# Adaptive-norm block: windowed attention, gated spatial MLP and output projection

A Trainium2 kernel in Tile, and a series of changes to it. Each change is traced through the code, then its result is given.

The kernel works on 32 blocks of 128 rows in three phases: attention over neighbouring blocks, a gated MLP that mixes the positions within each block, four blocks at a time, and an output projection built from seven half-size products for each pair of blocks. TensorE multiplies float32 values that were split into a high and a low part, while VectorE, ScalarE and GpSimd do the splits, norms and gates, and DMAs from the sync and scalar queues move the data. Intermediate rows pass through the DRAM tiles `yT`, and the scaled output weights with their sums pass through the DRAM tiles `wB`. SBUF and PSUM tiles take turns on the slots of their tags, and the scheduler derives the waits from the recorded reads and writes of each tile. Some instructions are also held in code order by `tc.keep_in_program_order`.

## The inputs

The reference program's inputs, by name, type and shape:

~~~text
x: float32 [1, 4096, 1024]
c: float32 [1, 1024]
w_ada: float32 [1, 1024, 3072]
b_ada: float32 [1, 3072]
norm_gain: float32 [1, 1024]
w_in: float32 [1, 1024, 2816]
q_gain: float32 [1, 64]
k_gain: float32 [1, 64]
sink: float32 [1, 8]
w_s: float32 [1, 8, 128, 128]
b_s: float32 [1, 8, 128]
w_out: float32 [1, 1024, 1024]
~~~

## The kernel

This version passes the check below. Parts that the changes do not touch are left out, as marked.

~~~python
import math
from contextlib import ExitStack
import concourse.bass as bass
import concourse.tile as tile
from concourse import mybir
from concourse.masks import make_identity
F32 = mybir.dt.float32
F32R = mybir.dt.float32r
AF = mybir.ActivationFunctionType
ALU = mybir.AluOpType
AX = mybir.AxisListType
PSUM = bass.MemoryType.PSUM
DRAM = bass.MemoryType.DRAM
P = 128
S = 4096
D = 1024
KC = D // P
NB = S // P
NH = 8
NKV = 2
QPK = NH // NKV
HD = 64
NG = 8
DA = NH * HD
DKV = NKV * HD
DG = NG * HD
C1 = 2 * DA + 2 * DKV
C2 = 3 * DG
EPS = 1e-6
MASKED = -1e34
TUNE = dict(pin0=4, pin1=4, pinx=1, pinb=1, sqb=2, gfb=3, pk=3, pq=0, pg=0, bg0=4, vm=[[], ["v0", "v1", "g0", "g1",
# ... lines 32 to 35 left out
def body(tc, x, xT, c, cT, w_adaT, b_adaT, w_gate, b_gate, ngT, w_in, q_gain, k_gain, sink, wsT, bsT, w_out, out):
    nc = tc.nc
    V, A, G, T = nc.vector, nc.scalar, nc.gpsimd, nc.tensor
    ctx = ExitStack()
    const = ctx.enter_context(tc.tile_pool(name="const", bufs=1))
    dram = ctx.enter_context(tc.tile_pool(name="dram", bufs=1, space=DRAM))
    yT = [[dram.tile([P, 4, P], F32, name=f"yT{b}_{h}") for h in range(2)] for b in range(NB)]
    wB = {m: dram.tile([P, KC // 2, 512], F32, name=f"wB_{m}") for m in ("B11", "T2", "T3", "T1", "B21", "B22", "T4")}
    chained = [False]
    def pe(ins):
        if chained[0]:
            tc.keep_in_program_order(ins)
    def mm(ps, lhsT, rhs, start, stop):
        pe(T.matmul(ps, lhsT, rhs, start=start, stop=stop))
    def tr(ps, src):
        pe(T.transpose(ps, src, ident))
    def flat(t):
        return t.rearrange("p a b -> p (a b)")
    ident = const.tile([P, P], F32, name="ident")
    ones = const.tile([P, P], F32, name="ones")
    mhalf = const.tile([P, 16], F32, name="mhalf")
    rstd = const.tile([P, NB], F32, name="rstd")
    gcol = const.tile([P, KC], F32, name="gcol")
    shift = const.tile([P, KC], F32, name="shift")
    scol = const.tile([P, KC], F32, name="scol")
    scolg = const.tile([P, KC], F32, name="scolg")
    bada = const.tile([P, 2, KC], F32, name="bada")
    ng = const.tile([P, KC], F32, name="ng")
    bias2 = const.tile([P, C2], F32, name="bias2")
    def rsqrt_mean(dst, src, n, width):
        V.tensor_scalar(dst, src, 1.0 / n, EPS, ALU.mult, ALU.add)
        G.tensor_tensor(dst, dst, mhalf[:, :width], ALU.pow)
    def proj_ops(ps, n, xh, xl, wh, wl, c0, first=True, last=True):
        def one(k, j):
            l, r = ((xh, wh), (xh, wl), (xl, wh))[j]
            mm(ps[:, :n], l[k] if isinstance(l, list) else l[:, k], r[k][:, c0 : c0 + n], first and k == 0 and j == 0, last and k == KC - 1 and j == 2)
        return [[(lambda k=k, j=j: one(k, j)) for j in range(3)] for k in range(KC)]
    def split_x(pool, xr, b, eng, bufs=2, pin=False):
        xh = pool.tile([P, KC, P], F32R, tag="xh", name=f"xh{b}", bufs=bufs)
        xl = pool.tile([P, KC, P], F32R, tag="xl", name=f"xl{b}", bufs=bufs)
        A.copy(xh, xr)
        ins = eng.tensor_tensor(xl, xr, xh.bitcast(F32), ALU.subtract)
        if pin:
            tc.keep_in_program_order(ins)
        return xh, xl
    def load_xT(pool, b, bufs=2, tail=False):
        t = pool.tile([P, KC, P], F32, tag="xraw", name=f"xraw{b}" + "v" * tail, bufs=bufs)
        nc.sync.dma_start(t, xT[b])
        return t
    ps_mm, ps_s, ps_t, ps_o = (
        ctx.enter_context(tc.tile_pool(name=f"ps_{t}", bufs=2, space=PSUM)) for t in ("mm", "s", "t", "o")
    )
    turn = [0]
    def bank(kinds, name):
        t = kinds[turn[0] % len(kinds)]
        turn[0] += 1
        pool = {"m": ps_mm, "s": ps_s, "t": ps_t, "o": ps_o}[t]
        return pool.tile([P, 512], F32, tag="mm" if t == "m" else t, name=name)
    p1 = ExitStack()
    base = ctx.enter_context(tc.tile_pool(name="base", bufs=1))
    right = ExitStack()
    wr = right.enter_context(tc.tile_pool(name="w1", bufs=1, side="right"))
    CA = DA + 2 * DKV
    w1h, w1l, wgh, wgl = [], [], [], []
    for k in range(KC):
        w1h.append(wr.tile([P, CA], F32R, name=f"w1h{k}"))
        w1l.append(wr.tile([P, CA], F32R, name=f"w1l{k}"))
    for k in range(KC):
        wgh.append(base.tile([P, DA], F32R, tag=f"h{k}", name=f"wgh{k}"))
        wgl.append(base.tile([P, DA], F32R, tag=f"l{k}", name=f"wgl{k}"))
    bias1 = base.tile([P, C1], F32, tag="bias1", name="bias1")
    ap = base
    cp = p1.enter_context(tc.tile_pool(name="c1", bufs=1))
    negd = cp.tile([P, 3, 3, P], F32, name="negd")
    pow2 = cp.tile([P, NH + NKV], F32, name="pow2")
    kgain = cp.tile([P, HD], F32, name="kgain")
    nsink = cp.tile([P, NH], F32, name="nsink")
    sinkb = cp.tile([P, NH], F32, name="sinkb")
    kT = [[cp.tile([P, 3, P], F32R, name=f"kT{j}_{i}") for i in range(2)] for j in range(NKV)]
# ... lines 115 to 117 left out
    NS = 3
    LAG = 3
    def load1(b):
        d = blk.setdefault(b, {})
        d["xr"] = load_xT(ap, b)
        load_tok(b)
    def load_tok(b, pool=None):
        d = blk[b]
        xt = (pool or ap).tile([P, D], F32, tag="xtok", name=f"xtok{b}", bufs=1)
        ins = nc.sync.dma_start(xt, x[b * P : (b + 1) * P])
        if b >= NS and TUNE["pinx"]:
            tc.keep_in_program_order(ins)
        d["xt"] = xt
    def stats1(b):
        xt = blk[b]["xt"]
        A.activation(xt, xt, AF.Square, accum_out=rstd[:, b : b + 1])
        rsqrt_mean(rstd[:, b : b + 1], rstd[:, b : b + 1], D, 1)
    def split1(b):
        blk[b]["xh"], blk[b]["xl"] = split_x(ap, blk[b]["xr"], b, G, pin=TUNE["pin0"] <= b <= TUNE["pin1"])
    def post(b, n, ps):
        {"k": post_kv, "q": post_q, "g": post_g}[n](b, ps)
    def main1(b, n, ps, done):
        w, wh, wl, c0, cost = {
            "k": (2 * DKV, w1h, w1l, DA, 109),
            "q": (DA, w1h, w1l, 0, 216),
            "g": (DA, wgh, wgl, 0, 216),
        }[n]
        fs = [f for kk in proj_ops(ps, w, blk[b]["xh"], blk[b]["xl"], wh, wl, c0) for f in kk]
        if done:
            last = fs[-1]
            fs[-1] = lambda: (last(), done(b, n, ps))
        return [(cost, f) for f in fs]
    def mains1(i):
# ... lines 151 to 160 left out
        for b, n in parts:
            if n == "f":
                ops += main_f(b)
            else:
                ps = ps_mm.tile([P, 512], F32, tag="mm", name=f"p{n}{b}")
                ops += main1(b, n, ps, post)
        return ops
    NC = 4
# ... lines 169 to 172 left out
    def load_v(b):
        if b < NC:
            raws2[b] = load_xT(base, b, tail=True)
    def split_v(b):
        while n_split["x"] < NC and (n_split["x"] < 2 or last_use[n_split["x"] - 2] < b):
            n = n_split["x"]
            xs[n] = split_x(base, raws2[n], f"{n}v", G)
            n_split["x"] += 1
            load_v(n + 2)
    def split_wf(n, upto):
        while n_split[n] < min(upto, KC // 2):
            n_split[n] += 1
            split_w2(n, n_split[n] - 1)
    def evac_v(b, ps):
        vfs[b] = vr.tile([P, NG, HD], F32, tag="vf", name=f"vf{b}", bufs=NC)
        V.scalar_tensor_tensor(flat(vfs[b]), ps, rstd[:, b : b + 1], bias2[:, DG : 2 * DG], ALU.mult, ALU.add)
    def evac_g(b, ps):
        if b < 2:
            gfs[b] = base.tile([P, DG], F32, tag="bgw", name=f"gfm{b}", bufs=2)
        else:
            if b == 2:
                t = base.tile([P, D], F32, tag="xtok", name="gfm23", bufs=1)
                gfs[2], gfs[3] = t[:, :DG], t[:, DG:]
        V.scalar_tensor_tensor(gfs[b], ps, rstd[:, b : b + 1], bias2[:, 2 * DG :], ALU.mult, ALU.add)
    def norm_v(b, sq):
        vf = vfs[b]
        A.activation(sq, vf, AF.Square)
        ss = base.tile([P, NG], F32, tag="ssv", name=f"ssv{b}", bufs=4)
        V.tensor_reduce(ss, sq, axis=AX.X, op=ALU.add)
        rsqrt_mean(ss, ss, HD, NG)
        V.tensor_mul(vf, vf, ss.unsqueeze(2).to_broadcast([P, NG, HD]))
    def fill_norm(b):
        if not sqs:
            sqs.append(base.tile([P, C1], F32, tag="bias1", name="sqs"))
        norm_v(b, sqs[0][:, (b % 2) * DG : (b % 2 + 1) * DG].rearrange("p (g d) -> p g d", g=NG))
    def main_f(f):
        n, b = f[0], int(f[1])
        ps = ps_mm.tile([P, 512], F32, tag="mm", name=f"p{n}2_{b}")
        box = {}
        def start():
            split_v(fill.index(f))
            split_wf(n, KC)
            box["f"] = [q for kk in proj_ops(ps, DG, *xs[b], *w2[n], 0) for q in kk]
        def end():
            if n == "v":
                evac_v(b, ps)
                if TUNE["vn"]:
                    fill_norm(b)
            else:
                evac_g(b, ps)
            split_v(fill.index(f) + 1)
        ops = [(0, start)] + [(216, lambda n=n: box["f"][n]()) for n in range(3 * KC)]
        return ops + [(0, end)]
    with tc.tile_pool(name="start", bufs=1) as st:
        scb = st.tile([P, D], F32, name="scb")
        qgain = st.tile([P, HD], F32, name="qgain")
# ... lines 229 to 241 left out
        def ada_col(part, k, dst):
            w = st.tile([P, D], F32, tag="wada", name=f"wada{part}_{k}", bufs=4)
            r0 = part * D + k * P
            nc.sync.dma_start(w, w_adaT[r0 : r0 + P])
            V.tensor_tensor_reduce(w, w, scb, 1.0, 0.0, ALU.mult, ALU.add, dst[:, k : k + 1])
        pss = {}
        for p, t, names in ((ps_mm, "mm", ("pkk",)), (ps_s, "s", ("q0", "q1")), (ps_t, "t", ("g0", "g1")), (ps_o, "o", ("pk2", "q2"))):
            for n in names:
                pss[n] = p.tile([P, 512], F32, tag=t, name=f"start_{n}")
# ... lines 251 to 255 left out
        def start_x(b):
# ... lines 257 to 259 left out
            else:
                xh, xl = [], []
                for i in range(2):
                    t = [base.tile([P, KC // 2, P], (F32, F32R, F32R)[j], tag=("ph", "ph", "pl")[j], name=f"x2{i}{j}", bufs=4)
# ... lines 264 to 275 left out
        def masks():
            tmp = st.tile([P, D], F32, tag="xtok", name="tmp", bufs=1)
# ... lines 278 to 291 left out
        def bias_step(k):
            ada_col(0, k, shift)
            sk, (raw, rawg) = shift[:, k : k + 1], raws[k]
            V.tensor_add(sk, sk, bada[:, 0, k : k + 1])
            if k == 0:
                V.tensor_scalar_mul(bias1[:, :CA], raw, sk)
                A.activation(bias1[:, CA:], rawg, AF.Copy, scale=sk)
            else:
                V.scalar_tensor_tensor(bias1[:, :CA], raw, sk, bias1[:, :CA], ALU.mult, ALU.add)
                t = base.tile([P, 2, DA], F32, tag="qT", name=f"tb{k}", bufs=2)[:, 0]
                A.activation(t, rawg, AF.Copy, scale=sk)
                G.tensor_tensor(bias1[:, CA:], bias1[:, CA:], t, ALU.add)
        xr0 = None
        def scale_step(k):
# ... lines 306 to 309 left out
            raw = st.tile([P, CA], F32, tag="raw", name=f"w1raw{k}", bufs=4)
            tag, bufs = ("th", 1) if k % 4 == 3 else ("gf", 3)
            rawg = base.tile([P, DA], F32, tag=tag, name=f"wgraw{k}", bufs=bufs)
# ... lines 313 to 322 left out
        for k in range(KC):
# ... lines 324 to 327 left out
            t = base.tile([P, DA], F32, tag="qf", name=f"tg{k}", bufs=2)
# ... lines 329 to 359 left out
    hq = p1.enter_context(tc.tile_pool(name="q1", bufs=1, reuse_waits="tile"))
    hp = p1.enter_context(tc.tile_pool(name="h1", bufs=2, reuse_waits="tile"))
    def alloc_qk(b):
        d = blk[b]
        if "ss" not in d:
            d["ss"] = hp.tile([P, NH + NKV], F32, tag="ss", name=f"ss{b}")
            d["sq"] = hq.tile([P, NH + NKV, HD], F32, tag="sq", name=f"sq{b}", bufs=TUNE["sqb"])
    def post_kv(b, pk):
# ... lines 368 to 370 left out
        kvf = hq.tile([P, 2, NKV, HD], F32, tag="kvf", name=f"kvf{b}", bufs=2)
# ... lines 372 to 377 left out
        vs = hp.tile([P, NKV, 2, HD], F32R, tag="vs", name=f"vs{b}", bufs=5)
# ... lines 379 to 386 left out
    def post_q(b, pq):
        d = blk[b]
        rs = rstd[:, b : b + 1]
        qf = base.tile([P, NH, HD], F32, tag="qf", name=f"qf{b}", bufs=2)
        V.scalar_tensor_tensor(flat(qf), pq, rs, bias1[:, :DA], ALU.mult, ALU.add)
        d["q"] = qf
        alloc_qk(b)
        A.activation(d["sq"][:, :NH], qf, AF.Square)
        d["done"] = d.get("done", 0) + 1
        if d["done"] == 2:
            norm_qk(b)
    def rnorm(b, c0, c1):
        sq, ss = blk[b]["sq"][:, c0:c1], blk[b]["ss"][:, c0:c1]
        V.tensor_reduce(ss, sq, axis=AX.X, op=ALU.add)
        rsqrt_mean(ss, ss, HD, c1 - c0)
        if c0 == 0:
            V.tensor_mul(ss, ss, pow2[:, c0:c1])
    def norm_qk(b):
        d = blk[b]
        if b >= TUNE["ksplit"]:
            rnorm(b, 0, NH + NKV)
            norm_k(b)
        else:
            rnorm(b, 0, NH)
        norm_q(b)
    def norm_k(b):
        d = blk[b]
        ss, k = d["ss"], d["k"]
        E = G if b < TUNE["pk"] else V
        E.tensor_mul(k, k, ss[:, NH:].unsqueeze(2).to_broadcast([P, NKV, HD]))
        E.tensor_mul(k, k, kgain.unsqueeze(1).to_broadcast([P, NKV, HD]))
    def norm_q(b):
        d = blk[b]
        ss, qf = d["ss"], d["q"]
        E1 = V if TUNE["qeng"] == "V" and b >= TUNE["pq"] else G
        E1.tensor_mul(qf, qf, ss[:, :NH].unsqueeze(2).to_broadcast([P, NH, HD]))
    def post_g(b, pg):
        gf = base.tile([P, DA], F32, tag="gf", name=f"gf{b}", bufs=TUNE["gfb"])
        V.scalar_tensor_tensor(gf, pg, rstd[:, b : b + 1], bias1[:, DA + 2 * DKV :], ALU.mult, ALU.add)
        blk[b]["gf"] = gf
    def tr_k(b):
        pt = ps_t.tile([P, P], F32, tag="t", name=f"pkT{b}")
        tr(pt, flat(blk[b]["k"]))
        for j in range(NKV):
            src = pt[j * HD : (j + 1) * HD]
            hi, lo = (t[:, b % 3] for t in kT[j])
            A.copy(hi[:HD], src)
            A.copy(hi[HD:], src)
            V.tensor_tensor(lo[:HD], src, hi[:HD].bitcast(F32), ALU.subtract)
    def tr_q(b):
        d = blk[b]
        d["qT"] = base.tile([P, NH, P], F32R, tag="qT", name=f"qT{b}", bufs=2)
        qf = flat(d["q"])
        pt = ps_s.tile([P, 4, P], F32, tag="s", name=f"pqT{b}")
        for i in range(4):
            tr(pt[:, i], qf[:, i * P : (i + 1) * P])
        for e in range(2):
            src = pt[e * HD : (e + 1) * HD]
            hi, lo = d["qT"][:HD, e::2], d["qT"][HD:, e::2]
            A.copy(hi, src)
            V.tensor_tensor(lo, src, hi.bitcast(F32), ALU.subtract)
    def slots(b):
        by = {(b + r) % 3: b + r for r in (-1, 0, 1) if 0 <= b + r < NB}
        s = sorted(by)
        assert s[-1] - s[0] + 1 == len(s)
        return by, s[0], s[-1] + 1
    def silu1(bs):
        for b in bs:
            g = blk[b]["gf"]
            t = base.tile([P, DA], F32, tag="th", name=f"th{b}", bufs=1)
            A.activation(t, g, AF.Tanh, scale=0.5)
            if b < TUNE["pg"]:
                G.tensor_scalar(t, t, 1.0, 1.0, ALU.add, ALU.mult)
                G.tensor_tensor(g, g, t, ALU.mult)
            else:
                V.scalar_tensor_tensor(g, t, 1.0, g, ALU.add, ALU.mult)
    def qk(b, h):
# ... lines 464 to 466 left out
        if i == 0:
            d["m", j] = hp.tile([P, QPK], F32, tag="mx", name=f"mx{b}_{j}")
            d["pr", j] = []
            d["den", j] = hp.tile([P, QPK], F32, tag="den", name=f"den{b}_{j}")
        m = d["m", j]
        pss = ps_s.tile([P, 3, P], F32, tag="s", name=f"s{b}_{h}")
        for a in range(2):
            mm(pss[:, s0:s1], d["qT"][:, h], kT[j][a][:, s0:s1], a == 0, a == 1)
        t = hp.tile([P, 3, P], F32, tag="pr", name=f"pr{b}_{h}", bufs=8)
# ... lines 476 to 482 left out
    def softmax(b, j):
# ... lines 484 to 487 left out
        es = hp.tile([P, QPK], F32, tag="es", name=f"es{b}_{j}")
# ... lines 489 to 495 left out
    def pt_(b, j, a):
        d = blk[b]
        pt = ps_t.tile([P, QPK, P], F32, tag="t", name=f"pT{b}_{j}_{a}")
        for i in range(QPK):
            tr(pt[:, i], d["pr", j][i][:, a])
        ph = base.tile([P, QPK, P], F32R, tag="ph", name=f"ph{b}_{j}_{a}", bufs=4)
        pl = base.tile([P, QPK, P], F32R, tag="pl", name=f"pl{b}_{j}_{a}", bufs=4)
        A.copy(ph, pt)
        V.tensor_tensor(pl, pt, ph.bitcast(F32), ALU.subtract)
        d["p", j, a] = ph, pl
    def pv_(b, j, a):
        d = blk[b]
        by, s0, s1 = slots(b)
        if a == s0:
            d["po", j] = ps_o.tile([P, QPK, P], F32, tag="o", name=f"po{b}_{j}")
        po = d["po", j]
        lhs = flat(blk[by[a]]["vs"][:, j])
        ph, pl = d["p", j, a]
        mm(po, lhs, ph, a == s0, False)
        mm(po, lhs, pl, False, a == s1 - 1)
        if a == s1 - 1:
            if j == 0:
                d["y"] = hp.tile([P, 4, P], F32, tag="y", name=f"y{b}")
            lo = hp.tile([HD, QPK, P], F32, tag="lo", name=f"lo{b}_{j}", bufs=1)
# ... lines 520 to 522 left out
    def finish1(b):
        d = blk[b]
        V.tensor_tensor(d["y"], d["y"], d["pg"], ALU.mult)
        (nc.scalar if b == NB - 1 else nc.sync).dma_start(yT[b][0], d["y"])
    def tr_g(b):
        d = blk[b]
        pt = ps_s.tile([P, 4, P], F32, tag="s", name=f"gT{b}")
        for i in range(4):
            tr(pt[:, i], d["gf"][:, i * P : (i + 1) * P])
        d["pg"] = pt
    def bg_bias2(n):
        k, t = divmod(n, 3)
        if k >= KC:
            return
        c0 = 512 * t
        w = ap.tile([P, 512], F32, tag="bgw", name=f"bgw{n}", bufs=2)
        ins = nc.sync.dma_start(w, w_in[k * P : (k + 1) * P, C1 + c0 : C1 + c0 + 512])
        if TUNE["pinb"]:
            tc.keep_in_program_order(ins)
        acc = bias2[:, c0 : c0 + 512]
        if k == 0:
# ... lines 544 to 546 left out
    def end_bias2(t):
        acc = bias2[:, 512 * t : 512 * t + 512]
        pb = ps_t.tile([P, 512], F32, tag="t", name=f"pb2_{t}")
        mm(pb, ones, acc, True, True)
        A.copy(acc, pb)
    def sides1(i):
        s = []
        def add(pos, f):
            s.append((pos, len(s), f))
        if 5 <= i + 2 < NB:
            add(TUNE["load"], lambda: load1(i + 2))
        if NS < i + 1 < NB:
            add(TUNE["split"], lambda: split1(i + 1))
            add(TUNE["stats"], lambda: stats1(i + 1))
# ... lines 561 to 566 left out
        a = i - LAG
        if 0 <= a < NB:
            for b in range(NB):
                if i == max(b + LAG - 1, NS):
                    add(TUNE["silu"] if b > 1 else 0.0, lambda b=b: silu1([b]))
# ... lines 572 to 579 left out
            add(max(TUNE["fin"], TUNE["pt0"] + TUNE["ptd"] * 5 + TUNE["pvlag"] + 0.001), lambda: finish1(a))
        if i == NB - 1:
            add(0.3, load_w2)
            add(0.31, load_w2)
            add(0.4, lambda: load_v(0))
            add(0.41, lambda: load_v(1))
        if i == NB:
            add(TUNE["vx"], lambda: split_v(0))
            for m in range(KC // 2):
                add(TUNE["wv0"] + TUNE["wvd"] * m, lambda m=m: split_wf("v", m + 1))
        for m in range(KC // 2):
            pos = TUNE["wg0"] + TUNE["wgd"] * m
            if i == NB + int(pos):
                add(pos % 1, lambda m=m: split_wf("g", m + 1))
        if i <= NB:
            add(TUNE["trk"], lambda: tr_k(i - 1))
            add(TUNE["trq"], lambda: tr_q(i - 1))
        return sorted(s, key=lambda t: t[:2])
    def run_iter(i):
        side = sides1(i)
        ops = mains1(i)
        total = sum(cst for cst, _ in ops)
        t = 0
        for cst, f in ops:
            while side and side[0][0] * total <= t:
                side.pop(0)[2]()
            f()
            t += cst
        for _, _, f in side:
            f()
    def end_bias1(c0, w):
        pb = ps_mm.tile([P, 512], F32, tag="mm", name=f"pb1_{c0}")
        mm(pb[:, :w], ones, bias1[:, c0 : c0 + w], True, True)
        A.copy(bias1[:, c0 : c0 + w], pb[:, :w])
    post(0, "k", pss[0, "k"])
# ... lines 615 to 618 left out
    pss[2, "g"] = ps_mm.tile([P, 512], F32, tag="mm", name="pg2")
    for kk in proj_ops(pss[2, "g"], DA, blk[2]["xh"], blk[2]["xl"], wgh, wgl, 0):
        for f in kk:
            f()
    for n, b in TUNE["sb"]:
# ... lines 624 to 628 left out
    for b in range(2):
        tr_k(b)
        tr_q(b)
    vr = None
    c2 = {"u": 0, "v": DG, "g": 2 * DG}
    def halves(name):
        out = []
        for i, t in enumerate(("qf", "qf", "gf", "th", "qT", "qT", "gf", "ph", "pl", "ph", "pl", "ph", "pl", "ph")):
            n = {"qf": 2, "gf": 3, "th": 1, "qT": 2, "ph": 4, "pl": 4}[t]
            if t == "qT":
                q = base.tile([P, 2, 512], F32R, tag=t, name=f"{name}{i}", bufs=n)
                out += [q[:, 0], q[:, 1]]
            else:
                out.append(base.tile([P, 512], F32R, tag=t, name=f"{name}{i}", bufs=n))
        return out
    def alloc_w2(pool, n):
        if n == "u":
            ts = halves("w2u")
            w2[n] = ts[::2], ts[1::2]
        else:
            w2[n] = [[pool.tile([P, DG], F32R, tag=f"{t}{k}", name=f"w2{n}{t}{k}") for k in range(KC)] for t in "hl"]
    pending = [(n, k2) for n in "vgu" for k2 in range(KC // 2)]
    loaded = {}
    def load_w2():
        if not pending:
            return
        n, k2 = pending.pop(0)
        c0 = C1 + c2[n]
        name = f"w2raw{n}{k2}"
        if (n, k2) == ("v", 1):
            raw = []
            for j in range(2):
                raw.append(base.tile([P, DG], F32, tag="bgw", name=f"{name}_{j}", bufs=2))
                nc.sync.dma_start(raw[j], w_in[(2 * k2 + j) * P : (2 * k2 + j + 1) * P, c0 : c0 + DG])
        else:
            if (n, k2) == ("v", 0):
                t = base.tile([P, D], F32, tag="xtok", name=name, bufs=1).rearrange("p (k c) -> p k c", k=2)
            else:
                t = vr.tile([P, 2, DG], F32, tag="raw2", name=name, bufs=3)
            raw = [t[:, j] for j in range(2)]
            src = w_in[2 * k2 * P : (2 * k2 + 2) * P, c0 : c0 + DG]
            nc.sync.dma_start(t, src.rearrange("(k p) c -> p k c", p=P))
        loaded[n, k2] = raw
    def split_w2(n, k2):
        raw = loaded.pop((n, k2))
        for j in range(2):
            k = 2 * k2 + j
# ... lines 676 to 678 left out
            if j == 0:
                V.tensor_scalar_mul(h, r, gk)
                V.scalar_tensor_tensor(l, r, gk, h.bitcast(F32), ALU.mult, ALU.subtract)
            else:
                G.tensor_scalar(r, r, gk, 1.0, ALU.mult, ALU.mult)
                A.copy(h, r)
                G.tensor_tensor(l, r, h.bitcast(F32), ALU.subtract)
        load_w2()
    for i in range(NS, NB + LAG):
        chained[0] = TUNE["ch0"] < i < NB + TUNE["unch"]
        run_iter(i)
        if i == NB - 1:
            right.close()
            vr = right.enter_context(tc.tile_pool(name="w2v", bufs=1, side="right", reuse_waits="tile"))
            alloc_w2(vr, "v")
            alloc_w2(base, "g")
            for _ in range(3):
                load_w2()
    chained[0] = False
    p1.close()
    p2 = ExitStack()
    alloc_w2(base, "u")
    hp = p2.enter_context(tc.tile_pool(name="h2", bufs=2, reuse_waits="tile"))
    ybuf = [base.tile([P, 512], F32, tag="gf", name="ybuf0", bufs=3), base.tile([P, 512], F32, tag="pl", name="ybuf1", bufs=4)]
    ybuf.append(hp.tile([P, 512], F32, name="ybuf2", bufs=1))
    gate = None
    nx = [0]
    def split2(b):
        nx[0] += 1
        xs[b] = split_x(base, load_xT(base, b), b, V if nx[0] < 3 else G)
    def proj2(b, n):
        ps = bank("mo" if b >= NC else "m", f"p{n}2_{b}")
        for kk in proj_ops(ps, DG, *xs[b], *w2[n], 0):
            for f in kk:
                f()
        return ps
    def hl_v(b, vh, vl):
        c = b % NC
        vf = vfs.pop(b)
        A.copy(vh[:, :, c], vf)
        V.tensor_tensor(vl[:, :, c], vf, vh[:, :, c].bitcast(F32), ALU.subtract)
    def gmlp_v(b, vh, vl):
        evac_v(b, proj2(b, "v"))
        sq = base.tile([P, D], F32, tag="xtok", name=f"sqv{b}", bufs=1)
        norm_v(b, sq[:, :DG].rearrange("p (g d) -> p g d", g=NG))
        hl_v(b, vh, vl)
    def gmlp_u(b, ug):
        c = b % NC
        pu = proj2(b, "u")
        V.scalar_tensor_tensor(ug[:, c], pu, rstd[:, b : b + 1], bias2[:, :DG], ALU.mult, ALU.add)
        V.tensor_mul(ug[:, c], ug[:, c], gfs.pop(b))
    def gmlp_gu(b, ug):
        pg = proj2(b, "g")
        gf = base.tile([P, DG], F32, tag="bgw", name=f"gfm{b}", bufs=2)
        V.scalar_tensor_tensor(gf, pg, rstd[:, b : b + 1], bias2[:, 2 * DG :], ALU.mult, ALU.add)
        A.activation(gf, gf, AF.Silu)
        gfs[b] = gf
        gmlp_u(b, ug)
    def gmlp_mix(b0, vh, vl, ug):
        for g2 in range(NG // 2):
            ps = ps_s.tile([P, 2, NC * HD], F32, tag="s", name=f"sv{b0}_{g2}")
            for gi in range(2):
                g = 2 * g2 + gi
                for i, (l, r) in enumerate(((wsh, vh), (wsh, vl), (wsl, vh))):
                    mm(ps[:, gi], l[:, g], flat(r[:, g]), i == 0, i == 2)
            for gi in range(2):
                g = 2 * g2 + gi
                dst = ug[:, :, g * HD : (g + 1) * HD]
                V.scalar_tensor_tensor(dst, ps[:, gi].rearrange("p (c e) -> p c e", c=NC), bs[:, g : g + 1], dst,
                                       ALU.add, ALU.mult)
        for c in range(NC):
            pt = ps_t.tile([P, 4, P], F32, tag="t", name=f"yT{b0}_{c}")
            for i in range(4):
                tr(pt[:, i], ug[:, c, i * P : (i + 1) * P])
            y = ybuf[(b0 + c) % 3]
            A.copy(y, flat(pt))
            nc.scalar.dma_start(yT[b0 + c][1], y.rearrange("p (a b) -> p a b", a=4))
    def bg_gate(k):
        nonlocal gate
        if k == 0:
            gate = base.tile([P, C1], F32, tag="bias1", name="gate")[:, :D]
        w = vr.tile([P, D], F32, tag="raw2", name=f"wg{k}", bufs=3)
        nc.sync.dma_start(w, w_gate[k * P : (k + 1) * P])
        if k == 0:
            V.tensor_scalar_mul(gate, w, scolg[:, 0:1])
        else:
            V.scalar_tensor_tensor(gate, w, scolg[:, k : k + 1], gate, ALU.mult, ALU.add)
    def end_gate():
        w = vr.tile([P, D], F32, tag="raw2", name="bgate", bufs=3)
        nc.sync.dma_start(w, b_gate.to_broadcast([P, D]))
        for i in range(2):
            cs = slice(i * 512, (i + 1) * 512)
            ps = ps_t.tile([P, 512], F32, tag="t", name=f"gps{i}")
            mm(ps, ones, gate[:, cs], True, True)
            V.tensor_tensor(gate[:, cs], ps, w[:, cs], ALU.add)
    chunk = {}
    def wo_rows(k):
        chunk["r"] = []
        for kk in (k, k + KC // 2):
            t = vr.tile([P, D], F32, tag="raw2", name=f"woraw{kk}", bufs=3)
            tc.keep_in_program_order(nc.sync.dma_start(t, w_out[kk * P : (kk + 1) * P]))
            V.tensor_mul(t, t, gate)
            chunk["r"].append(t)
    def wo_sums(k):
        ra, rb = chunk["r"]
        t = vr.tile([P, D], F32, tag="raw2", name=f"wosum{k}", bufs=3)
        b11, b12, b21, b22 = ra[:, :512], ra[:, 512:], rb[:, :512], rb[:, 512:]
        t1, t2 = t[:, :512], t[:, 512:]
        V.tensor_tensor(t1, b12, b11, ALU.subtract)
        V.tensor_tensor(t2, b22, t1, ALU.subtract)
        V.tensor_tensor(b12, b22, b12, ALU.subtract)
        for m, src in (("B11", b11), ("T1", t1), ("T2", t2), ("T3", b12), ("B21", b21), ("B22", b22)):
            nc.sync.dma_start(wB[m][:, k], src)
        chunk["t4"] = (b21, t2)
    def wo_last(k):
        b21, t2 = chunk["t4"]
        V.tensor_tensor(b21, b21, t2, ALU.subtract)
        nc.sync.dma_start(wB["T4"][:, k], b21)
    SUMS = ("S1", "S2", "S3", "S4")
    ORDER = (("A11", "B11", "X"), ("S2", "T2", "Y"), ("S3", "T3", "Z"), ("S1", "T1", "Y"), ("A12", "B21", "X"),
             ("S4", "B22", "Y"), ("A22", "T4", "Z"))
    NP = NB // 2
    wts, staged, raw3, opnd, sums3, xt3, banks, part = {}, {}, {}, {}, {}, {}, {}, {}
    def stage_w(m, i, pool, tag, bufs):
        t = pool.tile([P, 2, 512], F32, tag=tag, name=f"st{m}_{i}", bufs=bufs)
        nc.sync.dma_start(t, wB[m][:, 2 * i : 2 * i + 2])
        staged[m, i] = t
    def split_wm(m, i, eng=None):
        t = staged.pop((m, i))
        for j in range(2):
            h, l = (wts[m][a][2 * i + j] for a in range(2))
            A.copy(h, t[:, j])
            ins = (eng or V).tensor_tensor(l, t[:, j], h.bitcast(F32), ALU.subtract)
            if eng:
                tc.keep_in_program_order(ins)
    def load3(p):
        return [nc.sync.dma_start(raw3[p % 2][i][:, 4 * h : 4 * h + 4], yT[2 * p + i][h]) for i in range(2) for h in range(2)]
    def load_x3(p):
        for i in range(2):
            b = 2 * p + i
            nc.sync.dma_start(xt3[p % 2][i], x[b * P : (b + 1) * P])
    def quarters(p):
        r = raw3[p % 2]
        return {f"A{i + 1}{h + 1}": flat(r[i][:, 4 * h : 4 * h + 4]) for i in range(2) for h in range(2)}
    def sum3(p, names):
        q = quarters(p) | sums3
        for n in names:
            a, b, op = {"S1": ("A21", "A22", ALU.add), "S2": ("S1", "A11", ALU.subtract),
                        "S3": ("A11", "A21", ALU.subtract), "S4": ("A12", "S2", ALU.subtract)}[n]
            G.tensor_tensor(sums3[n], q[a], q[b], op)
    def prep3(p, i, pin=False):
        n = ORDER[i][0]
        src = (quarters(p) | sums3)[n]
        h, l = opnd[n]
        A.copy(flat(h), src)
        ins = V.tensor_tensor(flat(l), src, flat(h).bitcast(F32), ALU.subtract)
        if pin:
            tc.keep_in_program_order(ins)
    def prod3(p, i):
        n, m, z = ORDER[i]
        if i == 0:
            banks.update(
                (z, pool.tile([P, 512], F32, tag=t, name=f"o{z}{p}")) for z, pool, t in (("X", ps_mm, "mm"), ("Y", ps_o, "o"), ("Z", ps_s, "s"))
            )
        ps, (xh, xl), (wh, wl) = banks[z], opnd[n], wts[m]
        for k in range(KC // 2):
            for j, (l, r) in enumerate(((xh, wh), (xh, wl), (xl, wh))):
                pe(T.matmul(ps, l[:, k], r[k], start=i < 3 and k == 0 and j == 0, stop=k == KC // 2 - 1 and j == 2,
                            skip_group_check=i >= 3))
    def post3(p, i):
        p1, u2, u4 = part["p1"], part["u2"], ybuf[0]
        if i == 0:
            A.copy(p1, banks["X"])
        if i == 1:
            V.tensor_tensor(u2, banks["Y"], p1, ALU.add)
        if i == 3:
            V.tensor_tensor(u4, banks["Y"], p1, ALU.add)
    def out3(p, i):
        (x11, x12), (x21, x22) = ((t[:, :512], t[:, 512:]) for t in xt3[p % 2])
        z = None
        if i == 0:
            G.tensor_tensor(x12, x12, part["p1"], ALU.add)
        if i == 1:
            G.tensor_tensor(x21, x21, part["u2"], ALU.add)
        if i == 3:
            G.tensor_tensor(x22, x22, ybuf[0], ALU.add)
            z, dst, b, h = "Z", x22, 1, 1
        if i == 4:
            z, dst, b, h = "X", x11, 0, 0
        if i == 5:
            z, dst, b, h = "Y", x12, 0, 1
        if i == 6:
            z, dst, b, h = "Z", x21, 1, 0
        if z:
            V.tensor_tensor(dst, banks[z], dst, ALU.add)
            r0 = (2 * p + b) * P
            nc.sync.dma_start(out[r0 : r0 + P, h * 512 : (h + 1) * 512], dst)
    def w_tiles(ts):
        return ts[:4], ts[4:]
    def before_last():
        t = {n: [vr.tile([P, 512], F32R, tag=f"{n}{k}", name=f"wo3{n}{k}") for k in range(KC)] for n in "hl"}
        wts["B11"], wts["T2"] = (t["h"][:4], t["l"][:4]), (t["h"][4:], t["l"][4:])
        raw3[0] = [base.tile([P, KC, P], F32, tag="xraw", name=f"yr{i}", bufs=2) for i in range(2)]
        load3(0)
        for m, i in (("B11", 0), ("B11", 1), ("T2", 0)):
            stage_w(m, i, vr, "raw2", 3)
        g = base.tile([P, C1], F32, tag="bias1", name="s12")
        sums3["S1"], sums3["S2"] = g[:, :512], g[:, 512:1024]
        o = base.tile([P, 2, 4, P], F32R, tag="xtok", name="oA11", bufs=1)
        opnd["A11"] = o[:, 0], o[:, 1]
        opnd["S2"] = [vr.tile([P, 4, P], F32R, tag="vf", name=f"oS2{a}", bufs=NC) for a in "hl"]
        part["p1"], part["u2"] = (vr.tile([P, 512], F32, tag="vf", name=n, bufs=NC) for n in ("p1", "u2"))
    def before_last2():
        split_wm("B11", 0)
        split_wm("B11", 1)
        sum3(0, ("S1", "S2"))
        prep3(0, 0)
        stage_w("T2", 1, vr, "raw2", 3)
        split_wm("T2", 0)
        split_wm("T2", 1)
        prep3(0, 1)
    def behind_last():
        sums3.update((n, base.tile([P, 512], F32, tag="bgw", name=n, bufs=2)) for n in ("S3", "S4"))
        sum3(0, ("S3", "S4"))
        for i, m in enumerate(("T3", "T1")):
            wts[m] = [[base.tile([P, 512], F32R, tag=f"{t}{4 * i + k}", name=f"wo{m}{t}{k}") for k in range(4)] for t in "hl"]
        xx = [base.tile([P, 2, 4, P], F32R, tag=t, name=f"o{t}{i}", bufs=2) for t in ("xh", "xl") for i in range(2)]
        for n, o in zip(("S3", "S1", "A12", "S4"), xx):
            opnd[n] = o[:, 0], o[:, 1]
        hv = halves("wo")
        wts["B21"], wts["B22"] = w_tiles(hv[:8]), w_tiles(hv[8:])
        for i in range(2):
            stage_w("T3", i, vr, "raw2", 3)
        for i in range(2):
            split_wm("T3", i)
            stage_w("T1", i, vr, "raw2", 3)
        prep3(0, 2)
        prod3(0, 0)
        post3(0, 0)
        prod3(0, 1)
        post3(0, 1)
        pend.extend((m, i) for m in ("B21", "B22", "T4") for i in range(2))
        for i in range(2):
            split_wm("T1", i)
            ring()
        prep3(0, 3)
        prep3(0, 4)
    pend = []
    def ring():
        if pend:
            stage_w(*pend.pop(0), vr, "raw2", 3)
    def ready(m):
        for i in range(2):
            split_wm(m, i, (V, G)[i])
            ring()
    wsh = hp.tile([P, NG, P], F32R, name="wsh", bufs=1)
    wsl = hp.tile([P, NG, P], F32R, name="wsl", bufs=1)
    bs = hp.tile([P, NG], F32, name="bs", bufs=1)
    for b0 in range(0, NB, NC):
        vh = hp.tile([P, NG, NC, HD], F32R, tag="vh", name=f"vh{b0}", bufs=1)
        vl = hp.tile([P, NG, NC, HD], F32R, tag="vl", name=f"vl{b0}", bufs=1)
        ug = hp.tile([P, NC, DG], F32, tag="ug", name=f"ug{b0}", bufs=2)
        if b0 == 0:
            for m in range(KC // 2):
                split_w2("u", m)
            for b in range(NC):
                A.activation(gfs[b], gfs[b], AF.Silu)
            for b in range(NC):
                if not TUNE["vn"]:
                    fill_norm(b)
                hl_v(b, vh, vl)
            wsr = vr.tile([P, D], F32, tag="raw2", name="wsr", bufs=3)
            wsr3 = wsr.rearrange("p (g t) -> p g t", g=NG)
            nc.sync.dma_start(wsr3, wsT)
            nc.sync.dma_start(bs, bsT)
            A.copy(wsh, wsr3)
            G.tensor_tensor(wsl, wsr3, wsh.bitcast(F32), ALU.subtract)
            steps = [("u", b) for b in (2, 3, 0, 1)]
        else:
            steps = [(n, b) for b in range(b0, b0 + NC) for n in "vg"]
            if b0 + NC == NB:
                steps[5], steps[6] = steps[6], steps[5]
        steps.append(("v", b0 + NC))
        for (n, b), (_, nb) in zip(steps[:-1], steps[1:]):
            if nb != b and nb < NB and (n, b) != ("u", 2) and (nb < NC or nb not in xs):
                split2(nb)
            if n == "v":
                gmlp_v(b, vh, vl)
                if b == NB - 1:
                    before_last()
                continue
# ... lines 970 to 977 left out
            if 18 <= b < 30:
                (wo_rows, wo_sums, wo_last)[b % 3]((b - 18) // 3)
            if b == NB - 2:
                before_last2()
        if b0 + NC == NB:
            behind_last()
        gmlp_mix(b0, vh, vl, ug)
    ready("B21")
    p2.close()
    p3 = ExitStack()
    hp = p3.enter_context(tc.tile_pool(name="h3", bufs=1, reuse_waits="tile"))
    raw3[1] = [hp.tile([P, KC, P], F32, name=f"yr3_{i}") for i in range(2)]
    for q in range(2):
        xt3[q] = [hp.tile([P, D], F32, name=f"xt3_{q}{i}") for i in range(2)]
    o = hp.tile([P, 2, 4, P], F32R, name="oA22")
    opnd["A22"] = o[:, 0], o[:, 1]
    wts["T4"] = w_tiles([base.tile([P, 512], F32R, tag="pl", name="woT4_0", bufs=4)]
                        + [hp.tile([P, 512], F32R, name=f"woT4_{i}") for i in range(1, 8)])
    load_x3(0); load3(1)
    for h in []:
        pass
    for p in range(NP):
        if p:
            if p + 1 < NP:
                load_x3(p + 1)
                sum3(p + 1, SUMS)
        for i in range(7):
            if p or i > 1:
                prod3(p, i)
                post3(p, i)
                out3(p, i)
            if i == 3 and p + 2 < NP:
                load3(p + 2)
            if p == 0:
                if 1 <= i < 3:
                    ready(("B22", "T4")[i - 1])
                    prep3(0, i + 4, True)
                if i == 2:
                    out3(0, 0)
                    out3(0, 1)
                    load_x3(1)
                    sum3(1, SUMS)
                for q in {3: (0, 1, 2), 4: (3, 4), 5: (5,), 6: (6,)}.get(i, ()):
                    prep3(1, q)
            elif p + 1 < NP:
                prep3(p + 1, i)
    p3.close()
    right.close()
    ctx.close()
def kernel(x, c, w_ada, b_ada, norm_gain, w_in, q_gain, k_gain, sink, w_s, b_s, w_out):
# ... lines 1028 to 1030 left out
    def cols(a, n):
        return np.ascontiguousarray(np.asarray(a).reshape(n, KC, P).transpose(2, 0, 1))
    x = np.asarray(x).reshape(S, D)
    w_ada = np.asarray(w_ada).reshape(D, 3 * D)
    b_ada = np.asarray(b_ada).reshape(3, D)
    arrays = {
        "x": np.ascontiguousarray(x),
        "xT": np.ascontiguousarray(x.reshape(NB, P, KC, P).transpose(0, 3, 2, 1)),
        "c": np.ascontiguousarray(np.asarray(c).reshape(1, D)),
        "cT": cols(c, 1).reshape(P, KC),
# ... lines 1041 to 1050 left out
        "bsT": np.ascontiguousarray(np.asarray(b_s).reshape(NG, P).T),
        "w_out": np.ascontiguousarray(np.asarray(w_out).reshape(D, D)),
    }
    nc = bacc.Bacc("TRN2", target_bir_lowering=False, num_devices=1)
    args = [
        nc.dram_tensor(n, a.shape, mybir.dt.from_np(a.dtype), kind="ExternalInput").ap() for n, a in arrays.items()
    ]
    args.append(nc.dram_tensor("out", (S, D), F32, kind="ExternalOutput").ap())
    with tile.TileContext(nc) as tc:
        body(tc, *args)
    r = run_bass_kernel_spmd(nc, [arrays], core_ids=[0])
    return r.results[0]["out"].reshape(1, S, D)
~~~

## The check

Each version is built for the chip and then run in the instruction-level simulator with its race detector on. The run must end, and the outputs must be finite and agree with the reference within bounds. A version can fail by a data race (a PSUM bank conflict among them), a semaphore race, a deadlock, NaN or inf, wrong values, a read of memory that it has not written, or a refusal by the build. The simulator fills memory that was never written with NaN and refuses most reads of bytes that still belong to an earlier tile. Tile gives a tile its slot at its first write; tiles of one tag take their slots in the order in which the code first writes them, while other ready work may be reordered; a deadlock over slots is found when the kernel is built.

## Change 1, to the kernel above

~~~diff
--- before.py
+++ after.py
@@ -776,7 +776,7 @@
         chunk["r"] = []
         for kk in (k, k + KC // 2):
             t = vr.tile([P, D], F32, tag="raw2", name=f"woraw{kk}", bufs=3)
-            tc.keep_in_program_order(nc.sync.dma_start(t, w_out[kk * P : (kk + 1) * P]))
+            nc.sync.dma_start(t, w_out[kk * P : (kk + 1) * P])
             V.tensor_mul(t, t, gate)
             chunk["r"].append(t)
     def wo_sums(k):
~~~

The change drops `tc.keep_in_program_order` from the `w_out` loads in `wo_rows`, so the scheduler may place those loads among other work. Two things are to be checked: whether each `woraw` load still waits until every reader of its `raw2` slot's earlier tile is done, the `wB` stores included, and whether the turns of `woraw` and `wosum` on three `raw2` slots leave no cycle of waits.

For each k, `wo_rows` writes two `raw2` tiles and `wo_sums` a third. The readers are two `V.tensor_mul(t, t, gate)`, three subtracts and six stores in `wo_sums`, then the subtract and the `T4` store in `wo_last`. A slot changes owner only after every access of its old tile, stores included. The Trainium skill's page "DMA: Bandwidth & Descriptors" says that queue position does not show that data has landed and that the full semaphore count does, so this wait never came from the pin. An unpinned `woraw` load still carries it.

The line `(wo_rows, wo_sums, wo_last)[b % 3]((b - 18) // 3)` runs k = 0 to 3 over b = 18 to 29, which makes 12 tiles on 3 slots. They are first written as `woraw`, `woraw`, `wosum`, and the last user of a set is `wo_last(k)` at b = 20 + 3k, ahead of `wo_rows(k + 1)` at b = 21 + 3k. No instruction of set k reads a tile of set k + 1, so every wait points backward. Dropping the pin removes an order and adds no wait.

Verdict: it passes the check.

Result: the version passed the check.

## Change 2, on top of change 1

~~~diff
--- before.py
+++ after.py
@@ -808,11 +808,11 @@
         for j in range(2):
             h, l = (wts[m][a][2 * i + j] for a in range(2))
             A.copy(h, t[:, j])
-            ins = (eng or V).tensor_tensor(l, t[:, j], h.bitcast(F32), ALU.subtract)
-            if eng:
-                tc.keep_in_program_order(ins)
+            (eng or V).tensor_tensor(l, t[:, j], h.bitcast(F32), ALU.subtract)
     def load3(p):
-        return [nc.sync.dma_start(raw3[p % 2][i][:, 4 * h : 4 * h + 4], yT[2 * p + i][h]) for i in range(2) for h in range(2)]
+        for i in range(2):
+            for h in range(2):
+                nc.sync.dma_start(raw3[p % 2][i][:, 4 * h : 4 * h + 4], yT[2 * p + i][h])
     def load_x3(p):
         for i in range(2):
             b = 2 * p + i
@@ -826,14 +826,12 @@
             a, b, op = {"S1": ("A21", "A22", ALU.add), "S2": ("S1", "A11", ALU.subtract),
                         "S3": ("A11", "A21", ALU.subtract), "S4": ("A12", "S2", ALU.subtract)}[n]
             G.tensor_tensor(sums3[n], q[a], q[b], op)
-    def prep3(p, i, pin=False):
+    def prep3(p, i):
         n = ORDER[i][0]
         src = (quarters(p) | sums3)[n]
         h, l = opnd[n]
         A.copy(flat(h), src)
-        ins = V.tensor_tensor(flat(l), src, flat(h).bitcast(F32), ALU.subtract)
-        if pin:
-            tc.keep_in_program_order(ins)
+        V.tensor_tensor(flat(l), src, flat(h).bitcast(F32), ALU.subtract)
     def prod3(p, i):
         n, m, z = ORDER[i]
         if i == 0:
@@ -905,32 +903,14 @@
         xx = [base.tile([P, 2, 4, P], F32R, tag=t, name=f"o{t}{i}", bufs=2) for t in ("xh", "xl") for i in range(2)]
         for n, o in zip(("S3", "S1", "A12", "S4"), xx):
             opnd[n] = o[:, 0], o[:, 1]
-        hv = halves("wo")
-        wts["B21"], wts["B22"] = w_tiles(hv[:8]), w_tiles(hv[8:])
         for i in range(2):
             stage_w("T3", i, vr, "raw2", 3)
-        for i in range(2):
             split_wm("T3", i)
-            stage_w("T1", i, vr, "raw2", 3)
         prep3(0, 2)
         prod3(0, 0)
         post3(0, 0)
         prod3(0, 1)
         post3(0, 1)
-        pend.extend((m, i) for m in ("B21", "B22", "T4") for i in range(2))
-        for i in range(2):
-            split_wm("T1", i)
-            ring()
-        prep3(0, 3)
-        prep3(0, 4)
-    pend = []
-    def ring():
-        if pend:
-            stage_w(*pend.pop(0), vr, "raw2", 3)
-    def ready(m):
-        for i in range(2):
-            split_wm(m, i, (V, G)[i])
-            ring()
     wsh = hp.tile([P, NG, P], F32R, name="wsh", bufs=1)
     wsl = hp.tile([P, NG, P], F32R, name="wsl", bufs=1)
     bs = hp.tile([P, NG], F32, name="bs", bufs=1)
@@ -960,7 +940,7 @@
                 steps[5], steps[6] = steps[6], steps[5]
         steps.append(("v", b0 + NC))
         for (n, b), (_, nb) in zip(steps[:-1], steps[1:]):
-            if nb != b and nb < NB and (n, b) != ("u", 2) and (nb < NC or nb not in xs):
+            if nb != b and nb < NB and (n, b) != ("u", 2) and nb not in xs:
                 split2(nb)
             if n == "v":
                 gmlp_v(b, vh, vl)
@@ -982,7 +962,6 @@
         if b0 + NC == NB:
             behind_last()
         gmlp_mix(b0, vh, vl, ug)
-    ready("B21")
     p2.close()
     p3 = ExitStack()
     hp = p3.enter_context(tc.tile_pool(name="h3", bufs=1, reuse_waits="tile"))
@@ -991,11 +970,28 @@
         xt3[q] = [hp.tile([P, D], F32, name=f"xt3_{q}{i}") for i in range(2)]
     o = hp.tile([P, 2, 4, P], F32R, name="oA22")
     opnd["A22"] = o[:, 0], o[:, 1]
-    wts["T4"] = w_tiles([base.tile([P, 512], F32R, tag="pl", name="woT4_0", bufs=4)]
-                        + [hp.tile([P, 512], F32R, name=f"woT4_{i}") for i in range(1, 8)])
-    load_x3(0); load3(1)
-    for h in []:
-        pass
+    hv = halves("wo")
+    wts["B21"], wts["B22"] = w_tiles(hv[:8]), w_tiles(hv[8:])
+    late = ("T1", "B21", "B22", "T4")
+    stages = [(m, i) for m in late for i in range(2)]
+    for m, i in stages[:3]:
+        stage_w(m, i, hp, "stage", 3)
+    load_x3(0)
+    load3(1)
+    pend = stages[3:]
+    def ready(m):
+        for i in range(2):
+            split_wm(m, i, (V, G)[i])
+            if pend:
+                stage_w(*pend.pop(0), hp, "stage", 3)
+    r2 = [vr.tile([P, 2, 512], F32R, tag="raw2", name=f"woT4_{i}", bufs=3) for i in range(3)]
+    wts["T4"] = w_tiles([t[:, j] for t in r2 for j in range(2)]
+                        + [base.tile([P, 512], F32R, tag="pl", name="woT4_6", bufs=4), hp.tile([P, 512], F32R, name="woT4_7")])
+    prep3(0, 3)
+    ready("T1")
+    prep3(0, 4)
+    out3(0, 0)
+    out3(0, 1)
     for p in range(NP):
         if p:
             if p + 1 < NP:
@@ -1009,12 +1005,11 @@
             if i == 3 and p + 2 < NP:
                 load3(p + 2)
             if p == 0:
+                if 1 <= i < 4:
+                    ready(late[i])
                 if 1 <= i < 3:
-                    ready(("B22", "T4")[i - 1])
-                    prep3(0, i + 4, True)
+                    prep3(0, i + 4)
                 if i == 2:
-                    out3(0, 0)
-                    out3(0, 1)
                     load_x3(1)
                     sum3(1, SUMS)
                 for q in {3: (0, 1, 2), 4: (3, 4), 5: (5,), 6: (6,)}.get(i, ()):
~~~

The change drops the late pins, moves the `T1`, `B21`, `B22` and `T4` staging into a `stage` ring of `h3`, and shortens the condition for `split2`. Two things are to be checked: whether `xs[0]` and `xs[1]` still own their `xh` and `xl` slots when `gmlp_u` reads them, and whether each `stage` tile is split before its slot is refilled.

For `b0 == 0` the steps are `("u", b) for b in (2, 3, 0, 1)`. `split_v` has entered blocks 0 to 3 in `xs`, so `nb not in xs` is false for 0 and 1 and neither is split anew. `gmlp_u(0)` and `gmlp_u(1)` therefore read the tiles `xh0v` and `xh1v` of the fill. Tag `xh` has 2 slots, and these two tiles hold both until those matmuls are done.

`xh2v` is the third tile and waits for one of them. The first step, `gmlp_u(2)`, multiplies by `xs[2]`, so its PSUM tile `pu2_2` waits for `xh2v`. For b < `NC`, `bank("m", ...)` puts all four results on tag `mm`, first written in the order `pu2_2`, `pu2_3`, `pu2_0`, `pu2_1`. The matmuls into `pu2_0` and `pu2_1` are what would release `xh0v` and `xh1v`, and they stand behind `pu2_2`. The circle is closed.

The `stage` ring is in order: three tiles are loaded first, and in `ready` each further load follows a `split_wm` that frees one slot. The build stops over `xh` all the same.

Verdict: it deadlocks.

Result: the version deadlocked.

~~~text
DeadlockException: Deadlock detected!
Tile xh2v_9497 (needed by I-9499, InstTensorCopy from kernel.py::76) is waiting for a slot of tag 'xh' of pool 'base' (bufs=2); all of that tag's slots are held by xh0v_9098, xh1v_9104.
Tile xraw4_10002 (needed by I-10003, InstDMACopy from kernel.py::83) is waiting for a slot of tag 'xraw' of pool 'base' (bufs=2); all of that tag's slots are held by xraw2v_9102, xraw3v_9108.
Tile gate_10654 (needed by I-10657, InstTensorScalarPtr from kernel.py::763) is waiting for a slot of tag 'bias1' of pool 'base' (bufs=1); all of that tag's slots are held by sqs_9883.
Tile wg3_10955 (needed by I-10956, InstDMACopy from kernel.py::761) is waiting for a slot of tag 'raw2' of pool 'w2v' (bufs=3); all of that tag's slots are held by wg0_10655, wg1_10755, wg2_10855.
[cut]
~~~

## Change 3, to the kernel above

~~~diff
--- before.py
+++ after.py
@@ -808,11 +808,11 @@
         for j in range(2):
             h, l = (wts[m][a][2 * i + j] for a in range(2))
             A.copy(h, t[:, j])
-            ins = (eng or V).tensor_tensor(l, t[:, j], h.bitcast(F32), ALU.subtract)
-            if eng:
-                tc.keep_in_program_order(ins)
+            (eng or V).tensor_tensor(l, t[:, j], h.bitcast(F32), ALU.subtract)
     def load3(p):
-        return [nc.sync.dma_start(raw3[p % 2][i][:, 4 * h : 4 * h + 4], yT[2 * p + i][h]) for i in range(2) for h in range(2)]
+        for i in range(2):
+            for h in range(2):
+                nc.sync.dma_start(raw3[p % 2][i][:, 4 * h : 4 * h + 4], yT[2 * p + i][h])
     def load_x3(p):
         for i in range(2):
             b = 2 * p + i
@@ -826,14 +826,12 @@
             a, b, op = {"S1": ("A21", "A22", ALU.add), "S2": ("S1", "A11", ALU.subtract),
                         "S3": ("A11", "A21", ALU.subtract), "S4": ("A12", "S2", ALU.subtract)}[n]
             G.tensor_tensor(sums3[n], q[a], q[b], op)
-    def prep3(p, i, pin=False):
+    def prep3(p, i):
         n = ORDER[i][0]
         src = (quarters(p) | sums3)[n]
         h, l = opnd[n]
         A.copy(flat(h), src)
-        ins = V.tensor_tensor(flat(l), src, flat(h).bitcast(F32), ALU.subtract)
-        if pin:
-            tc.keep_in_program_order(ins)
+        V.tensor_tensor(flat(l), src, flat(h).bitcast(F32), ALU.subtract)
     def prod3(p, i):
         n, m, z = ORDER[i]
         if i == 0:
@@ -917,20 +915,10 @@
         post3(0, 0)
         prod3(0, 1)
         post3(0, 1)
-        pend.extend((m, i) for m in ("B21", "B22", "T4") for i in range(2))
         for i in range(2):
             split_wm("T1", i)
-            ring()
+            stage_w("B21", i, vr, "raw2", 3)
         prep3(0, 3)
-        prep3(0, 4)
-    pend = []
-    def ring():
-        if pend:
-            stage_w(*pend.pop(0), vr, "raw2", 3)
-    def ready(m):
-        for i in range(2):
-            split_wm(m, i, (V, G)[i])
-            ring()
     wsh = hp.tile([P, NG, P], F32R, name="wsh", bufs=1)
     wsl = hp.tile([P, NG, P], F32R, name="wsl", bufs=1)
     bs = hp.tile([P, NG], F32, name="bs", bufs=1)
@@ -982,7 +970,6 @@
         if b0 + NC == NB:
             behind_last()
         gmlp_mix(b0, vh, vl, ug)
-    ready("B21")
     p2.close()
     p3 = ExitStack()
     hp = p3.enter_context(tc.tile_pool(name="h3", bufs=1, reuse_waits="tile"))
@@ -991,11 +978,21 @@
         xt3[q] = [hp.tile([P, D], F32, name=f"xt3_{q}{i}") for i in range(2)]
     o = hp.tile([P, 2, 4, P], F32R, name="oA22")
     opnd["A22"] = o[:, 0], o[:, 1]
-    wts["T4"] = w_tiles([base.tile([P, 512], F32R, tag="pl", name="woT4_0", bufs=4)]
-                        + [hp.tile([P, 512], F32R, name=f"woT4_{i}") for i in range(1, 8)])
-    load_x3(0); load3(1)
-    for h in []:
-        pass
+    for m, i in (("B22", 0), ("B22", 1), ("T4", 0)):
+        stage_w(m, i, hp, "stage", 3)
+    load_x3(0)
+    pend = [("T4", 1)]
+    def ready(m):
+        for i in range(2):
+            split_wm(m, i, (V, G)[i])
+            if pend:
+                stage_w(*pend.pop(0), hp, "stage", 3)
+    r2 = [vr.tile([P, 2, 512], F32R, tag="raw2", name=f"woT4_{i}", bufs=3) for i in range(3)]
+    wts["T4"] = w_tiles([t[:, j] for t in r2 for j in range(2)]
+                        + [base.tile([P, 512], F32R, tag="pl", name="woT4_6", bufs=4), hp.tile([P, 512], F32R, name="woT4_7")])
+    prep3(0, 4)
+    ready("B21")
+    load3(1)
     for p in range(NP):
         if p:
             if p + 1 < NP:
@@ -1011,7 +1008,8 @@
             if p == 0:
                 if 1 <= i < 3:
                     ready(("B22", "T4")[i - 1])
-                    prep3(0, i + 4, True)
+                if 1 <= i < 3:
+                    prep3(0, i + 4)
                 if i == 2:
                     out3(0, 0)
                     out3(0, 1)
~~~

The change drops the late pins, stages `B22` and `T4` in an `h3` ring named `stage`, puts six of the eight `T4` weight chunks in three `raw2` tiles, and runs `ready("B21")` after `p2.close()`. Two things are to be checked: whether `stT4_1`, the fourth tile on three `stage` slots, can get its slot without a cycle of waits, and whether the `woT4_` tiles enter `raw2` only after the `stB21_` tiles are split.

Tag `stage` has 3 slots, first written by `stB22_0`, `stB22_1` and `stT4_0`. `pend` holds one entry, so `ready("B21")` issues the load of `stT4_1` after its first split, while all three slots are held. `stB22_0` is read by `split_wm("B22", 0, V)` at p = 0, i = 1, later in the code. That split reads `stB22_0` and writes halves on `gf`, `ph` and `pl`, whose earlier `w2u` tiles end with block 31. It needs nothing of `stT4_1`, and the sync loads behind it, such as `load3(1)`, are not pinned. The load can therefore wait while other work passes it, and the split at i = 2 comes after it.

On `raw2` the first writes run `stT3_0`, `stT3_1`, `stT1_0`, `stT1_1`, `stB21_0`, `stB21_1`, then the three `woT4_` tiles inside `ready("T4")` at i = 2. Three tiles need all 3 slots, so both `stB21_` tiles must have been read. Their readers stand in `ready("B21")` before the loop and touch no `T4` tile. No later tile is written on `raw2`, so the `T4` weights stay until the end.

Verdict: it passes the check.

Result: the version passed the check.

## Change 4, on top of change 3

~~~diff
--- before.py
+++ after.py
@@ -903,22 +903,14 @@
         xx = [base.tile([P, 2, 4, P], F32R, tag=t, name=f"o{t}{i}", bufs=2) for t in ("xh", "xl") for i in range(2)]
         for n, o in zip(("S3", "S1", "A12", "S4"), xx):
             opnd[n] = o[:, 0], o[:, 1]
-        hv = halves("wo")
-        wts["B21"], wts["B22"] = w_tiles(hv[:8]), w_tiles(hv[8:])
         for i in range(2):
             stage_w("T3", i, vr, "raw2", 3)
-        for i in range(2):
             split_wm("T3", i)
-            stage_w("T1", i, vr, "raw2", 3)
         prep3(0, 2)
         prod3(0, 0)
         post3(0, 0)
         prod3(0, 1)
         post3(0, 1)
-        for i in range(2):
-            split_wm("T1", i)
-            stage_w("B21", i, vr, "raw2", 3)
-        prep3(0, 3)
     wsh = hp.tile([P, NG, P], F32R, name="wsh", bufs=1)
     wsl = hp.tile([P, NG, P], F32R, name="wsl", bufs=1)
     bs = hp.tile([P, NG], F32, name="bs", bufs=1)
@@ -978,10 +970,15 @@
         xt3[q] = [hp.tile([P, D], F32, name=f"xt3_{q}{i}") for i in range(2)]
     o = hp.tile([P, 2, 4, P], F32R, name="oA22")
     opnd["A22"] = o[:, 0], o[:, 1]
-    for m, i in (("B22", 0), ("B22", 1), ("T4", 0)):
+    hv = halves("wo")
+    wts["B21"], wts["B22"] = w_tiles(hv[:8]), w_tiles(hv[8:])
+    late = ("T1", "B21", "B22", "T4")
+    stages = [(m, i) for m in late for i in range(2)]
+    for m, i in stages[:3]:
         stage_w(m, i, hp, "stage", 3)
     load_x3(0)
-    pend = [("T4", 1)]
+    load3(1)
+    pend = stages[3:]
     def ready(m):
         for i in range(2):
             split_wm(m, i, (V, G)[i])
@@ -990,9 +987,11 @@
     r2 = [vr.tile([P, 2, 512], F32R, tag="raw2", name=f"woT4_{i}", bufs=3) for i in range(3)]
     wts["T4"] = w_tiles([t[:, j] for t in r2 for j in range(2)]
                         + [base.tile([P, 512], F32R, tag="pl", name="woT4_6", bufs=4), hp.tile([P, 512], F32R, name="woT4_7")])
+    prep3(0, 3)
+    ready("T1")
     prep3(0, 4)
-    ready("B21")
-    load3(1)
+    out3(0, 0)
+    out3(0, 1)
     for p in range(NP):
         if p:
             if p + 1 < NP:
@@ -1006,13 +1005,11 @@
             if i == 3 and p + 2 < NP:
                 load3(p + 2)
             if p == 0:
-                if 1 <= i < 3:
-                    ready(("B22", "T4")[i - 1])
+                if 1 <= i < 4:
+                    ready(late[i])
                 if 1 <= i < 3:
                     prep3(0, i + 4)
                 if i == 2:
-                    out3(0, 0)
-                    out3(0, 1)
                     load_x3(1)
                     sum3(1, SUMS)
                 for q in {3: (0, 1, 2), 4: (3, 4), 5: (5,), 6: (6,)}.get(i, ()):
~~~

The change moves `halves("wo")` and the `T1` and `B21` staging behind `p2.close()`, runs four matrices through the `stage` ring, and issues `out3(0, 0)` and `out3(0, 1)` before the loop. Two things are to be checked: whether `ready` splits each matrix before the `prod3` that multiplies by it, and whether every `stage` refill follows, in code order, the split that frees its slot.

`late` is `("T1", "B21", "B22", "T4")`. `ready("T1")` stands before the loop, and inside it `ready(late[i])` runs at i = 1, 2 and 3 of p = 0. By `ORDER`, `prod3(0, 3)` multiplies by `T1`, `prod3(0, 4)` by `B21`, `prod3(0, 5)` by `B22` and `prod3(0, 6)` by `T4`. The splits of the last three come three trips ahead of their products, and `T1` is split before the loop begins. `T3`, used at i = 2, is still split in `behind_last`. Each product thus reads weights already written in code order, and the recorded dependency supplies the wait.

The 3 `stage` slots start with (T1, 0), (T1, 1) and (B21, 0), which leaves five entries in `pend`. `ready` stages one entry after each split: (B21, 1) follows the split of (T1, 0), (B22, 0) that of (T1, 1), (B22, 1) that of (B21, 0), (T4, 0) that of (B21, 1), and (T4, 1) that of (B22, 0). After five refills `pend` is empty. At every refill one tile has just had its last reader, so no refill waits on code behind it.

Verdict: it passes the check.

Result: the version passed the check.

## Change 5, on top of change 4

~~~diff
--- before.py
+++ after.py
@@ -776,7 +776,7 @@
         chunk["r"] = []
         for kk in (k, k + KC // 2):
             t = vr.tile([P, D], F32, tag="raw2", name=f"woraw{kk}", bufs=3)
-            tc.keep_in_program_order(nc.sync.dma_start(t, w_out[kk * P : (kk + 1) * P]))
+            nc.sync.dma_start(t, w_out[kk * P : (kk + 1) * P])
             V.tensor_mul(t, t, gate)
             chunk["r"].append(t)
     def wo_sums(k):
@@ -903,9 +903,13 @@
         xx = [base.tile([P, 2, 4, P], F32R, tag=t, name=f"o{t}{i}", bufs=2) for t in ("xh", "xl") for i in range(2)]
         for n, o in zip(("S3", "S1", "A12", "S4"), xx):
             opnd[n] = o[:, 0], o[:, 1]
+        hv = halves("wo")
+        wts["B21"], wts["B22"] = w_tiles(hv[:8]), w_tiles(hv[8:])
         for i in range(2):
             stage_w("T3", i, vr, "raw2", 3)
+        for i in range(2):
             split_wm("T3", i)
+            stage_w("T1", i, vr, "raw2", 3)
         prep3(0, 2)
         prod3(0, 0)
         post3(0, 0)
~~~

The change unpins the `w_out` loads and adds to `behind_last` a `halves("wo")` call and `T1` staging in `raw2`, while the later copies of both remain. Two things are to be checked: whether the `raw2` slots of the first `stT1_` tiles are released for the `woT4_` tiles, and whether the second `wts` and `staged` entries are the ones that `split_wm` and `prod3` use throughout.

In `behind_last` the first writes on `raw2` are `stT3_0`, `stT3_1`, `stT1_0` and `stT1_1`. Each `T1` load there follows a split of a `T3` half, so at most two of these tiles still await a reader when the next is written, and 3 slots suffice. The two `T1` tiles are never read, so their only access is the load itself, and a tile is released when all its accesses are complete. The three `woT4_` tiles are first written by `ready("T4")` at p = 0, i = 3. They need all 3 slots, which hang on the two finished loads and on the split of `stT3_1`, all earlier in the code.

`staged["T1", i]` is set again by `stage_w(m, i, hp, "stage", 3)` before `ready("T1")`, so `staged.pop` yields the `h3` tiles. `wts["B21"]` and `wts["B22"]` are set again from the second `halves("wo")`, before the first split at i = 1 and the first product at i = 4. The tiles of the first call are never written, and a tile takes its slot only at its first write, so they occupy nothing.

Verdict: it passes the check.

Result: the version passed the check.
